# A change to a kernel

A Trainium2 kernel in raw Bass. Each change is traced through the code before it is run; then its result is given, and at the end why.

## The inputs

From the reference program:

~~~python
D_MODEL = 1024
BATCH = 1
SEQ = 1024
DEPTH = 1
DEC_BATCH = 8
DEC_SEQ = 8
PAST_LEN = 4096
PAGE_SIZE = 128
POOL_WINDOWS = (2, 4, 8, 16)
POOL_GROUPS = len(POOL_WINDOWS)
POOL_GROUP_DIM = D_MODEL // 8
POOL_DIM = POOL_GROUPS * POOL_GROUP_DIM
POOL_STATE = max(POOL_WINDOWS) - 1
N_HEADS = 8
QK_NOPE = 64
QK_ROPE = 32
QK_HEAD = QK_NOPE + QK_ROPE
V_HEAD = 64
Q_LORA = 384
KV_LORA = 256
ATTN_DIM = N_HEADS * V_HEAD
ROPE_THETA = 10000.0
SCALE = QK_HEAD ** -0.5
Q_BLOCK = 128
NEG = -1e30
N_BRANCH = 2
OFF_KV = Q_LORA
OFF_KR = OFF_KV + KV_LORA
OFF_POOL = OFF_KR + QK_ROPE
OFF_GATE = OFF_POOL + POOL_DIM
IN_COLS = OFF_GATE + N_BRANCH * D_MODEL
PEER_HEADS = 8
PEER_NKEYS = 128
PEER_EXPERTS = PEER_NKEYS * PEER_NKEYS
PEER_QDIM = 256
PEER_HALF = PEER_QDIM // 2
PEER_TOPK = 16
PEER_BLOCK = 128
EPS = 1e-6
kernel_name = 'pool_mla_peer_hybrid_step'
~~~

The reference program's inputs, by name, type and shape:

~~~text
x_prompt: float32 [1, 1024, 1024]
x_sample: float32 [8, 8, 1024]
cache_ckv: float32 [1, 320, 128, 256]
cache_krope: float32 [1, 320, 128, 32]
state_pool: float32 [1, 8, 15, 512]
page_table: int32 [8, 32]
norm1_w: float32 [1, 1024]
w_in: float32 [1, 1024, 3232]
q_lat_norm_w: float32 [1, 384]
w_q_up: float32 [1, 384, 8, 96]
kv_lat_norm_w: float32 [1, 256]
w_uk: float32 [1, 256, 8, 64]
w_uv: float32 [1, 256, 8, 64]
q_norm_w: float32 [1, 96]
k_norm_w: float32 [1, 96]
w_attn_br: float32 [1, 512, 1024]
pool_lin_w: float32 [1, 4, 128, 128]
pool_scale: float32 [1, 512]
w_pool_br: float32 [1, 512, 1024]
w_out: float32 [1, 1024, 1024]
norm2_w: float32 [1, 1024]
peer_w_q: float32 [1, 1024, 2048]
peer_keys: float32 [1, 8, 2, 128, 128]
peer_u: float32 [1, 16384, 1024]
peer_v: float32 [1, 16384, 1024]
~~~

## The kernel

This version passes the check below. Parts that the changes do not touch are left out, as marked.

~~~python
from contextlib import ExitStack
import concourse.bass as bass
from concourse import mybir
F32 = mybir.dt.float32
U32 = mybir.dt.uint32
I32 = mybir.dt.int32
ALU = mybir.AluOpType
ACT = mybir.ActivationFunctionType
AX = mybir.AxisListType.X
ds = bass.ds
D, SEQ, DB, DQ = 1024, 1024, 8, 8
P = 128
KD = D // P
NS = DB * DQ
TOK = SEQ + 2 * NS
NT = TOK // P
PT = SEQ // P
NW = 384
NN = TOK // NW
H, DN, DR, DH = 8, 64, 32, 96
QL, KL = 384, 256
G, STATE = 4, 15
PAD = 16
PAGE, NPAGES, NPHYS = 128, 32, 320
GP = 4
GROUPS = NPAGES // GP
PGW = KL + 1 + DR
NK, TOPK = 128, 16
NEXP = NK * NK
ROUTES = PT * H + H // 2
NEG = -1e30
# ... lines 32 to 38 stand in the diff
        self.tensor = tensor
    def at(self, word, parts, *dims):
        n = 1
        for d in dims:
            n *= d
        v = self.tensor[0:parts, word:word + n]
        if len(dims) == 2:
            return v.rearrange("p (a b) -> p a b", a=dims[0])
        if len(dims) == 3:
            return v.rearrange("p (a b c) -> p a b c", a=dims[0], b=dims[1])
        return v
def wait_apart(eng, sem, value, met):
    value = eng.compute_val(value)
    eng.wait_ge(*met)
    eng.wait_ge(sem, value)
def one(ap):
    return ap.rearrange("p a b -> p (a b)")
def build(nc, I, O):
    with ExitStack() as ctx:
        ar = Arena(ctx.enter_context(nc.sbuf_tensor("arena", [P, TOP], F32)))
        const = ctx.enter_context(nc.sbuf_tensor("const", [P, CONST_COLS], F32))
        xn_dram = nc.dram_tensor("xn_spill", [P, KD, TOK], F32, kind="Internal").ap()
        new_rows = nc.dram_tensor("new_rows", [P, KL + DR], F32, kind="Internal").ap()
        table = ctx.enter_context(nc.sbuf_tensor("page_ids", [1, DB * NPAGES], I32))
        qk_norms = ctx.enter_context(nc.sbuf_tensor("qk_norms", [DH, 2], F32))
        s_dram = nc.dram_tensor("key_scores", [P, NT * H, 2 * NK], F32, kind="Internal").ap()
        C = {}
        col = 0
        for name, w in CONSTS:
            C[name] = const[:, col:col + w]
            col += w
        env = dict(nc=nc, I=I, O=O, ar=ar, C=C, const=const, xn_dram=xn_dram, new_rows=new_rows, s_dram=s_dram,
                   table=table, qk_norms=qk_norms, ids=ar.at(LATE, P, N_IDS).bitcast(U32), gates=ar.at(LATE + N_IDS, P, N_IDS))
        early = []
        def early_sem(name):
            early.append(nc.alloc_semaphore(name))
            return early[-1]
        env["early_sem"] = early_sem
        project(env)
        pool_and_values(env)
        prompt_attention(env)
        nc.clear_and_free_semaphores(early)
        nc.all_engine_barrier()
        sample_queries(env)
        prompt = Part(env, "p", 0, PT, 512, ar.at(AT, P, 4, TOK), ar.at(ZL, P, G, TOK), (YALL + PT * D, XN2 + PT * D))
        merge(env, prompt)
        residual(env, prompt)
        peer_scores(env, prompt)
        peer(env, "p", 0, PT * H, True)
        sample_output(env)
        sample = Part(env, "s", PT, 1, P, ar.at(ATS, P, 4, P), ar.at(ZLS, P, G, P), (YALL, YALL + D))
        merge(env, sample)
        residual(env, sample)
        peer_scores(env, sample)
        peer(env, "s", PT * H, H // 2, False)
CONSTS = [("ident", P), ("ones", P), ("causal", P), ("page_mask", NS), ("iota16", TOPK), ("w1", KD), ("wq_lat", 3),
          ("wkv", 2), ("wqk", 1), ("pool_scale", G), ("invcnt", G * PAD), ("eps", 1), ("fold", NS), ("pick", 2 * H - 1)]
CONST_COLS = sum(w for _, w in CONSTS)
TOP = 51984
N_IDS = ROUTES * TOPK
ZLS = TOP - G * P
QROPE = ZLS - H * NS
QLAT = QROPE - 2 * H * NS
ATS = QLAT - 4 * P
LATT = ATS - 2 * H * NS
LATE = LATT - 2 * N_IDS
QT = TOP - H * TOK
KT = QT - H * TOK
CT = KT - 2 * TOK
KRT = CT - TOK
UP = KRT - G * (PAD + TOK)
VV = 0
ZL = VV + PT * 512
AT = 17984
YALL = 0
XN2 = YALL + NT * D
XN2T = XN2 + NT * D
MT = XN2T + KD * SEQ
def project(env):
    nc, I, ar, C = env["nc"], env["I"], env["ar"], env["C"]
# ... lines 119 to 586 left out
def sample_queries(env):
# ... lines 588 to 594 left out
    with ExitStack() as ctx:
        sem = lambda n: ctx.enter_context(nc.semaphore(n))
# ... lines 597 to 638 left out
def merge(env, part):
# ... lines 640 to 649 left out
    with ExitStack() as ctx:
        sem = lambda n: ctx.enter_context(nc.semaphore("e_" + n + part.tag))
# ... lines 652 to 703 left out
def residual(env, part):
# ... lines 705 to 716 left out
    with ExitStack() as ctx:
        sem = lambda n: ctx.enter_context(nc.semaphore("f_" + n + part.tag))
# ... lines 719 to 808 left out
def peer_scores(env, part):
# ... lines 810 to 819 left out
    with ExitStack() as ctx:
        sem = lambda n: ctx.enter_context(nc.semaphore("g_" + n + part.tag))
# ... lines 822 to 875 left out
def sample_output(env):
# ... lines 877 to 879 left out
    with ExitStack() as ctx:
        sem = lambda n: ctx.enter_context(nc.semaphore("o_" + n))
# ... lines 882 to 901 left out
class Route:
    def __init__(self, env, w, sem, by_halves):
# ... lines 904 to 913 left out
        self.top, self.topi, self.topf = take(2, TOPK), take(2, TOPK).bitcast(U32), take(2, TOPK)
        self.cand, self.best, self.pos = take(TOPK, TOPK), take(TOPK), take(TOPK).bitcast(U32)
        self.hilo, self.hilof, self.hit = take(2, TOPK).bitcast(U32), take(2, TOPK), take(2 * TOPK, TOPK)
        self.e2, self.ef, self.ex = take(2, TOPK), take(TOPK), take(TOPK)
# ... lines 918 to 927 left out
    def softmax(self, act, c):
        act.wait_ge(self.b_done, c + 1)
        act.wait_ge(self.done, c)
        self.nc.scalar.activation(self.ex, self.best, ACT.Exp, bias=self.negb, accum_out=self.sm).then_inc(self.e_done, 1)
# ... lines 932 to 941 left out
    def top_sixteen(self):
# ... lines 943 to 948 left out
        v.tensor_tensor(self.cand, self.top[:, 0, :].unsqueeze(2).to_broadcast([P, TOPK, TOPK]),
                        self.top[:, 1, :].unsqueeze(1).to_broadcast([P, TOPK, TOPK]), ALU.add)
# ... lines 951 to 966 left out
    def experts(self, dve, c, r):
        v = self.nc.vector
        v.tensor_scalar(self.hilo[:, 0, :], self.pos, 4, None, ALU.logical_shift_right)
        v.tensor_scalar(self.hilo[:, 1, :], self.pos, TOPK - 1, None, ALU.bitwise_and)
# ... lines 971 to 973 left out
        v.tensor_tensor(self.hit, self.hilof.rearrange("p a b -> p (a b)").unsqueeze(2).to_broadcast([P, 2 * TOPK, TOPK]),
                        self.C["iota16"].unsqueeze(1).to_broadcast([P, 2 * TOPK, TOPK]), ALU.is_equal)
        v.drain()
        h4 = self.hit.rearrange("p (a b) c -> p a b c", a=2)
        v.tensor_tensor(h4, h4, self.topf.unsqueeze(2).to_broadcast([P, 2, TOPK, TOPK]), ALU.mult)
# ... lines 979 to 983 left out
        v.tensor_copy(self.ids[:, ds(r * TOPK, TOPK)], self.ef)
# ... lines 985 to 987 left out
        v.tensor_scalar(self.gates[:, ds(r * TOPK, TOPK)], self.ex, self.sm, None, ALU.mult)
        v.drain().then_inc(self.done, 1)
class Pages:
# ... lines 991 to 1048 left out
    def transposes(self, pe, j, at):
        t, src = self.nc.tensor, self.source(j)
        pe.wait_ge(self.t_out, at + j)
        for k in range(2):
            t.transpose(self.tp[:, k * P:(k + 1) * P], src[:, k * P:(k + 1) * P], self.C["ident"])
        t.transpose(self.tp[0:DR, KL:KL + P], src[:, KL + 1:PGW], self.C["ident"]).then_inc(self.t_done, 1)
    def keys(self, pe, j, at, gi, b):
        t = self.nc.tensor
        pe.wait_ge(self.t_out, at + j + 1)
        pe.wait_ge(self.ksq_done, at + j)
        for k in range(2):
            last = t.matmul(self.key, self.cTp[:, j % 2, k * P:(k + 1) * P], self.wuk[:, k, :], start=k == 0, stop=k == 1)
        last.then_inc(self.key_done, 1)
        if j == 0:
            pe.wait_ge(self.scaled, gi)
            pe.wait_ge(self.shift_done, gi)
        out = self.small_ps[:, j * NS:(j + 1) * NS]
        for k in range(2):
            t.matmul(out, self.cTp[:, j % 2, k * P:(k + 1) * P], self.qlat[:, k, ds(b * NS, NS)], start=k == 0, stop=False)
        t.matmul(out, self.cTp[0:DR, j % 2, KL:KL + P], self.qrope[0:DR, ds(b * NS, NS)], start=False, stop=True).then_inc(self.s_done, 1)
# ... lines 1069 to 1128 left out
    def key_norm(self, dve, j, at):
        dve.wait_ge(self.ksq_done, at + j + 1)
        self.nc.vector.tensor_reduce(out=self.ssn[:, j, :], in_=self.sqp[:, j % 2, :].rearrange("p (h d) -> p h d", h=H), axis=AX,
                                     op=ALU.add).then_inc(self.ks_done, 1)
# ... lines 1133 to 1183 left out
def peer(env, tag, r0, nr, with_pages):
# ... lines 1185 to 1188 left out
    u_ring = ar.at(w, P, RING, D); w += RING * D
    v_ring = ar.at(w, P, RING, D); w += RING * D
    diag = ar.at(w, P, TOPK, P); w += TOPK * P
# ... lines 1192 to 1194 left out
    a, a2, th, wt = (ar.at(w + 16 * j, P, TOPK) for j in range(4)); w += 64
    with ExitStack() as ctx:
        sem = lambda n: ctx.enter_context(nc.semaphore(tag + n))
        acc = ctx.enter_context(nc.psum_tensor("ps_acc" + tag, [P, 2, 2, 512], F32))
        ps = ctx.enter_context(nc.psum_tensor("ps_pages" + tag, [P, 4, 512], F32))
        rt = Route(env, w, sem, not with_pages)
        pg = Pages(env, rt.end, sem, ps) if with_pages else None
        assert (pg or rt).end <= LATE, ((pg or rt).end, LATE)
        PPB = Pages.PPB
        u_in, v_in = [sem(f"i_u_in{j}") for j in range(RING)], [sem(f"i_v_in{j}") for j in range(RING)]
# ... lines 1205 to 1232 left out
        def _(sp):
# ... lines 1234 to 1237 left out
            for c in range(4):
                rt.load(sp, c, r0 + c, s_dram)
            if pg:
                with sp.Fori(0, GROUPS - 1) as g:
                    pg.load_group(sp, 0, g + 1)
                    rt.load(sp, g + 4, r0 + g + 4, s_dram)
                with sp.Fori(1, DB - 1) as b:
                    pg.load_new(sp, b)
                    with sp.Fori(0, GROUPS) as g:
                        pg.load_group(sp, b, g)
                        rt.load(sp, b * GROUPS + g + 3, r0 + b * GROUPS + g + 3, s_dram)
                pg.load_new(sp, DB - 1)
                with sp.Fori(0, GROUPS - 3) as g:
                    pg.load_group(sp, DB - 1, g)
                    rt.load(sp, g + (DB - 1) * GROUPS + 3, g + r0 + (DB - 1) * GROUPS + 3, s_dram)
                for g in range(GROUPS - 3, GROUPS):
                    pg.load_group(sp, DB - 1, g)
                sp.wait_ge(acc_out, nr + 1)
                sp.dma_start(O["y_prompt"].rearrange("(t p) d -> p t d", p=P), yall[:, 0:PT, :]).then_inc(stored, 16)
                sp.wait_ge(stored, 16)
            else:
                sp.wait_ge(fold_out, 1)
                sp.dma_start(O["y_sample"], xcur[0:NS, :]).then_inc(stored, 16)
                sp.wait_ge(stored, 16)
        @block.gpsimd
        def _(pool):
            if pg:
                pg.clear()
            pool.wait_ge(rt.done, 1)
            for half in range(2):
                nc.gpsimd.tensor_copy(uid[half], ids[:, r0 * TOPK + half * 8:r0 * TOPK + half * 8 + 8]).then_inc(uid_set, 1)
                pool.wait_ge(uid_set, half + 1)
                for j in range(RING):
                    if half:
                        pool.wait_ge(u_used, j + 1)
                    gather(u_ring, j, uid[half][:, j:j + 1], "peer_u", u_in)
            def step(c, more):
                for half in range(2):
                    if more:
                        pool.wait_ge(u_used, c * 16 + half * 8 + 8)
                        pool.wait_ge(rt.done, c + 2)
                        nc.gpsimd.tensor_copy(uid[half], ids[:, ds((c + r0 + 1) * TOPK + half * 8, 8)]).then_inc(uid_set, 1)
                        pool.wait_ge(uid_set, c * 2 + half + 3)
                    pool.wait_ge(v_used, c * 16 + half * 8 + 8)
                    nc.gpsimd.tensor_copy(vid[half], ids[:, ds((c + r0) * TOPK + half * 8, 8)]).then_inc(vid_set, 1)
                    pool.wait_ge(vid_set, c * 2 + half + 1)
                    for j in range(RING):
                        if more:
                            wait_apart(pool, u_used, c * 16 + half * 8 + 8 + j + 1, (uid_set, 1))
                            gather(u_ring, j, uid[half][:, j:j + 1], "peer_u", u_in)
                        wait_apart(pool, v_used, c * 16 + half * 8 + 8 + j + 1, (vid_set, 1))
                        gather(v_ring, j, vid[half][:, j:j + 1], "peer_v", v_in)
            with pool.Fori(0, nr - 1) as c:
                step(c, True)
            step(nr - 1, False)
        @block.scalar
        def _(act):
            def set_x(c):
                if not isinstance(c, int) or c:
                    act.wait_ge(u_used, c * 16)
                nc.scalar.activation(xcur, one(xn2[:, ds((c + r0) // H, 1), :]), ACT.Copy).then_inc(x_set, 1)
            def tanh(n):
                act.wait_ge(act_in, n)
                nc.scalar.activation(th, th, ACT.Tanh, scale=0.7978845608028654).then_inc(tanh_done, 1)
            def step(c, b, g, par, left):
                act.wait_ge(w_done, c + 1)
                for s in range(TOPK):
                    act.wait_ge(v_used, c * 16 + s + 1)
                    nc.scalar.activation(diag[:, s, :], C["ident"], ACT.Copy, scale=wt[:, s:s + 1]).then_inc(diag_done, 1)
                if pg:
                    at, gi, n = b * PPB + g * GP, b * GROUPS + g, group_size(g)
                    pg.copy_page(act, 0, at)
                    for j in range(1, n):
                        pg.copy_page(act, j, at)
                        pg.square(act, j - 1, at)
                    pg.square(act, n - 1, at)
                    pg.square_rope(act, n, gi)
                    pg.root(act, n, gi)
                    pg.correct(act, gi)
                    pg.exponentials(act, n, gi)
                if left >= 1:
                    tanh(c + 2)
                if left >= 2:
                    set_x(c + 2)
                if left >= 3:
                    rt.softmax(act, c + 3)
                if pg and n > GP:
                    pg.copy_result(act, b)
# ... lines 1326 to 1334 stand in the diff
            def add(c, s, par):
                pe.wait_ge(diag_done, c * 16 + s + 1)
                pe.wait_ge(v_in[s % RING], (c * 2 + s // RING) * 16 + 16)
                for n in range(2):
                    last = nc.tensor.matmul(acc[:, par, n, :], diag[:, s, :], v_ring[:, s % RING, n * 512:(n + 1) * 512],
                                            start=s == 0, stop=s == TOPK - 1)
                last.then_inc(v_used, 1)
            def step(c, b, g, par, left):
                pe.wait_ge(acc_out, c)
                if pg:
                    at, gi, n = b * PPB + g * GP, b * GROUPS + g, group_size(g)
                for s in range(TOPK):
                    add(c, s, par)
                    if not pg:
                        continue
# ... lines 1350 to 1364 stand in the diff
            nc.tensor.drain().then_inc(v_used, 16)
            if pg:
                pe.wait_ge(pg.loaded, 32)
            steps(pe, step)
            if not with_pages:
                pe.wait_ge(acc_out, nr + 1)
                for n in range(2):
                    last = nc.tensor.matmul(ps[0:NS, n, :], C["fold"], yall[:, NT - 1, n * 512:(n + 1) * 512], start=True, stop=True)
                last.then_inc(fold_done, 1)
        @block.vector
        def _(dve):
            v, fence = nc.vector, nc.vector.drain
            def dot(c, s):
                if s == 0:
                    dve.wait_ge(x_set, c + 1)
                dve.wait_ge(u_in[s % RING], (c * 2 + s // RING) * 16 + 16)
                v.tensor_tensor_reduce(out=u_ring[:, s % RING, :], in0=u_ring[:, s % RING, :], in1=xcur, scale=1.0, scalar=0.0,
                                       op0=ALU.mult, op1=ALU.add, accum_out=a[:, s:s + 1]).then_inc(u_used, 1)
            def weights(c):
                fence()
                v.tensor_tensor(a2, a, a, ALU.mult)
                fence()
                v.tensor_scalar(a2, a2, 0.044715, 1.0, ALU.mult, ALU.add)
                fence()
                v.tensor_tensor(th, a2, a, ALU.mult)
                fence().then_inc(act_in, 1)
                v.scalar_tensor_tensor(out=a2, in0=a, scalar=0.5, in1=gates[:, ds((c + r0) * TOPK, TOPK)], op0=ALU.mult, op1=ALU.mult)
                fence()
                dve.wait_ge(tanh_done, c + 1)
                dve.wait_ge(diag_done, c * 16)
                v.scalar_tensor_tensor(out=wt, in0=th, scalar=1.0, in1=a2, op0=ALU.add, op1=ALU.mult).then_inc(w_done, 1)
            def collect(c, par):
                dve.wait_ge(v_used, c * 16 + 32)
                y = one(yall[:, ds((c + r0) // H, 1), :])
                v.tensor_tensor(y, y, acc[:, par, :, :].rearrange("p a b -> p (a b)"), ALU.add).then_inc(acc_out, 1)
                fence()
            def route(c):
                rt.top_eight(dve, c)
                rt.top_sixteen()
                rt.pairs()
                rt.experts(dve, c, c + r0)
            def step(c, b, g, par, left):
                if pg:
                    at, gi, n = b * PPB + g * GP, b * GROUPS + g, group_size(g)
                for s in range(TOPK):
                    if s < TOPK - LEAD:
                        if left >= 1:
                            dot(c + 1, s + LEAD)
                    else:
                        if s == TOPK - LEAD and left >= 1:
                            weights(c + 1)
                        if left >= 2:
                            dot(c + 2, s - (TOPK - LEAD))
                    if left >= 3:
                        if s == 1:
                            rt.top_eight(dve, c + 3)
                        if s == 2:
# ... lines 1422 to 1441 stand in the diff
                collect(c, par)
# ... lines 1443 to 1455 stand in the diff
                v.tensor_copy(xcur[0:NS, :], ps[0:NS, 0:2, :].rearrange("p a b -> p (a b)")).then_inc(fold_out, 1)
_OUTS = {"y_prompt": (SEQ, D), "y_sample": (NS, D), "ckvT": (P, 2, TOK), "kropeT": (DR, TOK),
         "poolT": (P, G, STATE), "poolsT": (P, G, DB, STATE)}
def constants():
    import numpy as np
    ident = np.eye(P, dtype=np.float32)
    k, q = np.arange(P), np.arange(P)
    causal = np.where(k[None, :] <= q[:, None], 0.0, NEG)
    hq = np.arange(NS) % DQ
    page_mask = np.where((k[:, None] < DQ) & (k[:, None] <= hq[None, :]), 0.0, NEG)
    inv = np.zeros((G, PAD))
    for g in range(G):
        inv[g] = 1.0 / np.minimum(np.arange(PAD) + 1, 2 << g)
    half = DR // 2
    pos = np.concatenate([np.arange(SEQ), 4096 + np.tile(np.arange(DQ), 2 * DB)]).astype(np.float32)
    freq = np.float32(10000.0) ** (-np.arange(half, dtype=np.float32) / np.float32(half))
    ang = (pos[None, :] * freq[:, None]).astype(np.float32)
    cos = np.concatenate([np.cos(ang)] * 2).astype(np.float32)
    sin = np.concatenate([-np.sin(ang), np.sin(ang)]).astype(np.float32)
    return dict(ident=ident, causal=causal, page_mask=page_mask, iota16=np.tile(np.arange(TOPK), (P, 1)),
                invcnt=np.tile(inv.reshape(1, -1), (P, 1)), fold=ident[:, 0:NS] + ident[:, NS:P],
                pick=np.tile(np.arange(2 * H - 1) == H - 1, (P, 1))), cos, sin
def kernel(**inp):
    import numpy as np
    import concourse.bacc as bacc
    from concourse.bass_utils import run_bass_kernel_spmd
    A = {k: np.asarray(v) for k, v in inp.items()}
    def chunked(w):
        return w.reshape(w.shape[0] // P, P, w.shape[1]).transpose(1, 0, 2)
    def cols(w):
        return w.reshape(-1, P).T
    xs = A["x_sample"].reshape(NS, D)
    x = np.concatenate([A["x_prompt"][0], xs, xs])
    win = A["w_in"][0]
    o_kr, o_pool, o_gate = QL + KL, QL + KL + DR, QL + KL + DR + G * P
    swap = np.r_[DR // 2:DR, 0:DR // 2]
    kr = win[:, o_kr:o_pool]
    front = np.concatenate([win[:, 0:o_kr], win[:, o_pool:o_gate], kr, kr[:, swap]], axis=1)
    wq = A["w_q_up"][0]
    tables, cos, sin = constants()
    norms = dict(ones=np.ones((P, P)), w1=cols(A["norm1_w"][0]), wq_lat=cols(A["q_lat_norm_w"][0]), wkv=cols(A["kv_lat_norm_w"][0]),
                 pool_scale=cols(A["pool_scale"][0]), eps=np.full((P, 1), EPS),
                 wqk=np.zeros((P, 1), np.float32))
    consts = np.concatenate([np.asarray({**tables, **norms}[n], np.float32) for n, _ in CONSTS], axis=1)
    merge_w = np.stack([np.concatenate([chunked(win[:, o_gate + a * D + d * P:o_gate + a * D + (d + 1) * P]) for a in range(2)]
                                       + [chunked(A[n][0][:, d * P:(d + 1) * P]) for n in ("w_attn_br", "w_pool_br")], axis=1)
                        for d in range(KD)])
    keys = A["peer_keys"][0].reshape(2 * H, NK, P).transpose(0, 2, 1)
    peer_w = np.stack([np.concatenate([chunked(A["peer_w_q"][0][:, j * P:(j + 1) * P]), keys[j][:, None, :]], axis=1) for j in range(2 * H)])
    arrays = {
        "consts": consts, "qk_norms": np.stack([A["q_norm_w"][0], A["k_norm_w"][0]], axis=1),
        "xT": chunked(x.T), "x_tok": x.reshape(NT, P, D), "cos": cos, "sin": sin,
        "spread": np.repeat(np.eye(H, dtype=np.float32)[:, :, None], DH, axis=2),
        "w_front": chunked(front), "w_q_up": chunked(wq.reshape(QL, H * DH)), "w_q_sw": chunked(wq[:, :, DN + swap].reshape(QL, H * DR)),
        "w_uk": chunked(A["w_uk"][0].reshape(KL, H * DN)), "w_ukT": A["w_uk"][0].transpose(2, 1, 0),
        "w_uv": chunked(A["w_uv"][0].reshape(KL, H * DN)), "pool_lin": A["pool_lin_w"][0].transpose(1, 0, 2),
        "stateT": A["state_pool"][0].reshape(DB, STATE, G, P).transpose(3, 2, 0, 1),
        "page_table": A["page_table"].reshape(1, DB * NPAGES), "cache_ckv": A["cache_ckv"][0], "cache_krope": A["cache_krope"][0],
        "w_merge": merge_w, "w_out": chunked(A["w_out"][0]), "norm2": np.tile(A["norm2_w"], (P, 1)), "w_peer": peer_w,
        "peer_u": A["peer_u"][0], "peer_v": A["peer_v"][0],
    }
    nc = bacc.Bacc("TRN2", target_bir_lowering=False, num_devices=1)
    ins, feed = {}, {}
    for name, a in arrays.items():
        a = np.ascontiguousarray(a)
        feed["in_" + name] = a
        ins[name] = nc.dram_tensor("in_" + name, a.shape, mybir.dt.from_np(a.dtype), kind="ExternalInput").ap()
    outs = {name: nc.dram_tensor("out_" + name, shape, F32, kind="ExternalOutput").ap() for name, shape in _OUTS.items()}
    build(nc, ins, outs)
    res = run_bass_kernel_spmd(nc, [feed], core_ids=[0]).results[0]
    got = {name: np.asarray(res["out_" + name]) for name in _OUTS}
    ckv = got["ckvT"].transpose(2, 1, 0).reshape(TOK, KL)
    kro = got["kropeT"].T
    return (got["y_prompt"].reshape(1, SEQ, D), got["y_sample"].reshape(DB, DQ, D),
            ckv[0:SEQ].reshape(1, 1, SEQ, KL), kro[0:SEQ].reshape(1, 1, SEQ, DR),
            got["poolT"].transpose(2, 1, 0).reshape(1, 1, STATE, G * P),
            ckv[SEQ:SEQ + NS].reshape(1, DB, DQ, KL), kro[SEQ:SEQ + NS].reshape(1, DB, DQ, DR),
            got["poolsT"].transpose(2, 3, 1, 0).reshape(1, DB, STATE, G * P))
~~~

## The check

Each version is built for the chip and then run in the instruction-level simulator with its race detector on. The run must end, and the outputs must be finite and agree with the reference within bounds. A version can fail by a data race, a semaphore race, a deadlock, NaN or inf, wrong values, a read of memory that it has not written, or a refusal by the build. The simulator fills memory that was never written with NaN and refuses most reads of bytes that still belong to an earlier tile.

## Change 1, to the kernel above

~~~diff
--- before.py
+++ after.py
@@ -32,7 +32,8 @@
 LOWEST = -3.0e38
 EPS = 1e-6
 RING = 8
-LEAD = 4
+LEAD = 2
+KEYS_AT = (3, 5, 7, 9, 10)
 W_FRONT = QL + KL + 4 * P + 2 * DR
 class Arena:
     def __init__(self, tensor):
@@ -1326,9 +1327,9 @@
             rt.softmax(act, 0)
             set_x(0)
             rt.softmax(act, 1)
-            rt.softmax(act, 2)
             tanh(1)
             set_x(1)
+            rt.softmax(act, 2)
             steps(act, step)
         @block.tensor
         def _(pe):
@@ -1350,15 +1351,16 @@
                     if s == 2:
                         pg.group_arrived(pe, b, g, n)
                         pg.transposes(pe, 0, at)
-                    if 0 <= s - 3 < n:
-                        if s - 2 < n:
-                            pg.transposes(pe, s - 2, at)
-                        pg.keys(pe, s - 3, at, gi, b)
-                    if s == 9:
+                    if s in KEYS_AT[:n]:
+                        j = KEYS_AT.index(s)
+                        if j + 1 < n:
+                            pg.transposes(pe, j + 1, at)
+                        pg.keys(pe, j, at, gi, b)
+                    if s == 11:
                         pg.maxima(pe, gi)
-                    if s == 10:
+                    if s == 12:
                         pg.spread_maxima(pe, gi)
-                    if s == 13:
+                    if s == 14:
                         pg.weigh(pe, n, gi)
                 if pg and n > GP:
                     pg.result(pe, b)
@@ -1422,20 +1424,20 @@
                             rt.top_sixteen()
                         if s == 3:
                             rt.pairs()
-                        if s == 15:
+                        if s == 6:
                             rt.experts(dve, c + 3, c + 3 + r0)
                     if pg:
-                        if 0 <= s - 4 < n:
-                            pg.key_norm(dve, s - 4, at)
-                        if s == 3 + n:
+                        if s - 1 in KEYS_AT[:n]:
+                            pg.key_norm(dve, KEYS_AT.index(s - 1), at)
+                        if s - 1 == KEYS_AT[n - 1]:
                             pg.norm_sum(dve, n, gi)
-                        if s == 8:
+                        if s == 11:
                             pg.scale(dve, n, at, gi)
-                        if s == 10:
+                        if s == 12:
                             pg.new_maximum(dve, gi)
-                        if s == 11:
+                        if s == 13:
                             pg.subtract(dve, n, gi)
-                        if s == 14:
+                        if s == 15:
                             pg.accumulate(dve, gi)
                             if n > GP:
                                 pg.divide(dve, b)
@@ -1443,13 +1445,16 @@
             fence().then_inc(acc_out, 1)
             if pg:
                 pg.start_batch()
-            for c in range(3):
-                route(c)
-            for s in range(TOPK):
+            route(0)
+            for s in range(RING):
+                dot(0, s)
+            route(1)
+            for s in range(RING, TOPK):
                 dot(0, s)
             weights(0)
             for s in range(LEAD):
                 dot(1, s)
+            route(2)
             steps(dve, step)
             if not with_pages:
                 dve.wait_ge(fold_done, 1)
~~~

### Trace

1. The hunks in order.
   - Hunk 1: `LEAD` goes from 4 to 2, and a tuple `KEYS_AT = (3, 5, 7, 9, 10)` appears.
   - Hunk 2: in the scalar engine's prologue `rt.softmax(act, 2)` moves behind `tanh(1)` and `set_x(1)`. Semaphores: `b_done`, `done`, `e_done`, `act_in`, `tanh_done`, `u_used`, `x_set`.
   - Hunk 3: on the tensor engine, page keys go to the slots in `KEYS_AT`; `maxima`, `spread_maxima` and `weigh` go to slots 11, 12 and 14.
   - Hunk 4: on the vector engine, `rt.experts(dve, c + 3, ...)` goes from slot 15 to slot 6; `key_norm`, `norm_sum`, `scale`, `new_maximum`, `subtract` and `accumulate` move to follow the keys. Buffers: `ids`, `gates`, `ex`, page PSUM.
   - Hunk 5: the vector prologue interleaves the routes with the dots of token block 0, and `route(2)` goes last.

2. `LEAD = 2` in the vector step. For s = 0..13, `dot(c + 1, s + LEAD)` covers dots 2..15. At s = 14 `weights(c + 1)` runs, then `dot(c + 2, 0)`; at s = 15, `dot(c + 2, 1)`. The prologue gives dots 0 and 1 of block 1, so step 0 starts at dot 2. Every dot is issued once. `dot(c + 2, 0)` waits `x_set >= c + 3`, which `set_x(c + 2)` gives after waiting `u_used >= (c + 2) * 16`; that count is reached by dot 15 of block c+1 at s = 13. This is consistent.

3. The prologues together. Is any wait in the new order circular?
   - Vector `route(0)` pairs with `rt.softmax(act, 0)`, first of the printed scalar calls. Scalar `set_x(0)` then raises `x_set` to 1.
   - Dots 0..7 of block 0 need `u_in[j] >= 16`; Pool starts those gathers at `rt.done >= 1`, which `route(0)` gives. Pool's second half waits `u_used >= j + 1`, met by these dots.
   - `route(1)` pairs with `rt.softmax(act, 1)`, which waits `done >= 1`. Nothing circular.
   - Dots 8..15 need `u_in[j] >= 32`, from the second half. `u_used` reaches 16.
   - `weights(0)` raises `act_in` to 1 and waits `tanh_done >= 1`; scalar is at `tanh(1)`, which waits `act_in >= 1`. Then `set_x(1)` waits `u_used >= 16` and raises `x_set` to 2.
   - `dot(1, 0)` waits `x_set >= 2` and `u_in[0] >= 48`. Pool's `step(0, True)` needs `u_used >= 8`, `rt.done >= 2` (from `route(1)`) and `v_used >= 8`, which the tensor engine's `nc.tensor.drain().then_inc(v_used, 16)` covers. The gathers for slots 0 and 1 go out.
   - `route(2)` comes last and `rt.softmax(act, 2)` comes after `set_x(1)`. They match. The move of `softmax(2)` is needed, since `route(2)` now follows `weights(0)`.
   The prologue closes: when `steps` begins, `act_in = 1`, `tanh_done = 1`, `x_set = 2`, `done = 3` and three softmaxes have raised `e_done` to 3.

4. Vector step c = 0 with left >= 3. At s = 1, 2, 3 come `top_eight`, `top_sixteen` and `pairs` for block 3; at s = 6 comes `rt.experts(dve, 3, 3 + r0)`. Which scalar instruction does this need? Its visible line `v.tensor_scalar(self.gates[:, ds(r * TOPK, TOPK)], self.ex, self.sm, None, ALU.mult)` reads `ex` and `sm`. The writer is `softmax`: `activation(self.ex, self.best, ACT.Exp, bias=self.negb, accum_out=self.sm).then_inc(self.e_done, 1)`. The wait itself falls in lines left out (971 to 973, 979 to 983 or 985 to 987). The signature shows that there is one: `experts(self, dve, c, r)` takes `dve` and `c`, and no printed line of it uses either, while `top_sixteen` takes neither. With `e_done` counted once per softmax, the need for block 3 is `e_done >= 4`.

5. When does the scalar engine issue `rt.softmax(act, 3)`? In scalar step c = 0 the order is: `w_done` wait, 16 diagonals, the page work, then `tanh(c + 2)`, `set_x(c + 2)`, `rt.softmax(act, c + 3)`. The diff moves only the prologue call, not this one. The Trainium skill's page on PSUM states that the ScalarE queue is strict FIFO, and a waiting instruction holds those behind it. So softmax 3 lies behind `tanh(2)`.

6. What does `tanh(2)` need? `act.wait_ge(act_in, n)` with n = 2. `act_in` is raised only by `fence().then_inc(act_in, 1)` in `weights`; `weights(0)` gave 1. The second increment is in `weights(1)`, which the vector step issues at `s == TOPK - LEAD`, now s = 14. That is after s = 6 in the same in-order stream. The circle for c = 0:
   - vector s = 6: `experts` of block 3 needs `e_done` 4;
   - `e_done` 4 comes from `softmax(3)`, behind `tanh(2)` on the scalar queue;
   - `tanh(2)` needs `act_in` 2, from vector s = 14, behind `experts`.
   Could another source break it? `set_x(2)`, also ahead of the softmax, needs `u_used >= 32`, which dot 15 of block 1 gives only at s = 13. It is a second edge into the same circle, from printed lines alone.

7. Did the version before have this circle? There `experts` was at s = 15, with `weights(c + 1)` at s = 12 and dot 15 of block c+1 at s = 11. Both edges pointed back in time, so the scalar engine reached the softmax before slot 15. The move to slot 6 reverses both. With pages on, the scalar engine's `pg.exponentials` also stands ahead of the softmax; its own waits are left out and are not needed for the finding.

8. Could the hidden part lack the `e_done` wait? Then the read of `ex` would be unordered with its write on another engine, and the passing version would have carried that hazard too. A wait is far the likelier reading, so a stall rather than a race.

9. The remaining slots. Keys at s = 3, 5, 7, 9 (and 10 when n = 5) each issue `transposes(j + 1)` before `keys(j)`, with transposes(0) at s = 2. `key_norm` follows at s = 4, 6, 8, 10 (11). `norm_sum` is at s = 10 for n = 4 and s = 11 for n = 5, printed after `key_norm` and before `scale` at 11. The order of `maxima` 11, `new_maximum` 12, `spread_maxima` 12, `subtract` 13 and `weigh` 14 follows the data flow; the bodies are left out. `KEYS_AT` has five entries, and `key_norm` looks up only `KEYS_AT[:n]`, so no index fails for n up to 5. No new buffer appears.

10. Weighing. The prologue and the page slots give no fault in the printed lines. The circle of steps 4 to 6 is met at the first step of the prompt part with left >= 3, on every schedule, because both queues are in order and no other increment exists. The forecast is a hang in `peer` for tag "p": vector waiting in `experts` for block 3, scalar waiting at `tanh(2)`, and the tensor and Pool engines stalling after them.

Verdict before the run: it deadlocks (chance of passing: 4 in 100).

### Result

The version deadlocked.

~~~text
DeadlockException: Deadlock detected!
simulate(): machine quiescent with 10 timeline(s) still parked — deadlock:
  Core 0: ACT waits for DVE, DVE waits for ACT.
  The program has branches, so an instruction said to be still to come may never run.
  Core 0: ACT is stuck at I-4283 (Activation, kernel.py:1103): pd_ks (Sem146) is 1 and must be >= 2. DVE I-7440 (TensorReduce, kernel.py:1132) adds 1 on each pass of its loop, and DVE is stuck in that loop at I-7474; 41 more instructions would add to it.
  Core 0: DVE is stuck at I-7474 (Reciprocal, kernel.py:987): ph_exp (Sem132) is 3 and must be >= 4. ACT I-4317 (Activation, kernel.py:932) would add 1, but comes 15 instructions after I-4283, where ACT is stuck; 6 more instructions would add to it.
  Core 0: PE is stuck at I-5588 (Matmult, kernel.py:1072): pd_pm (Sem151) is 0 and must be >= 1. DVE I-7516 (TensorReduce, kernel.py:1154) would add 1, but comes 28 instructions after I-7474, where DVE is stuck; 9 more instructions would add to it.
  Core 0: PL is stuck at I-3851 (RegisterMove, just before kernel.py:1231): pi_u_used (Sem181) is 25 and must be >= 26. DVE I-11067 (ISA, k
~~~

## Trying a fix

Steps 4 to 6 found this circle: DVE needs ph_exp at 4, has 3. ACT stops earlier than step 6 forecast, at pd_ks 1 of 2, since key_norm for page 1 follows experts at s = 6. The repair can issue the block's softmax before page work, preserving experts' new slot.

~~~diff
--- before.py
+++ after.py
@@ -1306,4 +1306,6 @@
                     act.wait_ge(v_used, c * 16 + s + 1)
                     nc.scalar.activation(diag[:, s, :], C["ident"], ACT.Copy, scale=wt[:, s:s + 1]).then_inc(diag_done, 1)
+                if left >= 3:
+                    rt.softmax(act, c + 3)
                 if pg:
                     at, gi, n = b * PPB + g * GP, b * GROUPS + g, group_size(g)
@@ -1321,6 +1323,4 @@
                 if left >= 2:
                     set_x(c + 2)
-                if left >= 3:
-                    rt.softmax(act, c + 3)
                 if pg and n > GP:
                     pg.copy_result(act, b)
~~~

After the diagonals, softmax needs only `done` from the previous experts and `b_done`, likely raised by slot 3. The page work follows, so the `e_done` wait of `experts` at slot 6 no longer depends on it. The risk is that `e_done` stops ordering page work before later vector writes; `tanh_done` at slot 14 still does. A `b_done` raised inside `experts`, or a hidden hazard of the new page slots, would fail the run. Both seem less likely than a pass. Chance of passing: 84 in 100.

The patched version passed the check.

The run confirms that the circle is gone for both `peer` calls with `experts` still at slot 6; the patched version was not run on a chip. The patch cures the fault. It adds an order: page work now also waits for `b_done` of block c + 3. "likely raised by slot 3" guessed at left-out lines; the pass supports it. By the printed order, `experts` behind `weights(c + 1)` in slot 14 or 15 should also break the circle, losing the early slot. The words "Steps 4 to 6 found this circle" hold only for the vector engine's wait on `e_done`: the reported circle closes through `ks_done`, which those steps do not name.

## Why change 1 failed

The rule: a wait at the head of an in-order queue holds all behind it, so nothing ahead of the awaited increment may need an instruction behind the wait. The Trainium skill's PSUM page calls ScalarE and VectorE strict FIFO, so a chip would hang too (not run). Before the change, `experts` at slot 15 stood behind each `key_norm` and behind `weights(c + 1)` at slot 12.

The trace in hindsight. Steps 4 and 5 decided it. Step 10 is false in "scalar waiting at `tanh(2)`" and in saying that the circle of steps 4 to 6 is the one met: the scalar engine stopped earlier, in the page work. The edges through `tanh(2)` and `set_x(2)` in step 6 exist in the code, but were not the ones met. Step 7 named only `pg.exponentials` of the page work and set its waits aside as "not needed for the finding"; the reported circle runs through an earlier page instruction. Steps 4 and 8 inferred the `e_done` wait from left-out lines; the message confirms it. It also shows that the prologue completes, and the patched version keeps the page slots of step 9. Step 9 says that each key issues `transposes(j + 1)`, which the guard `if j + 1 < n:` withholds from the last key; the fault does not depend on it.

To carry over. When a wait moves to an earlier slot of an unrolled step, find the increment in the other engine's step and list every wait ahead of it there; none may depend on an instruction that stands behind the moved wait in its own queue.
